# A change to a kernel

A Trainium2 kernel in Tile. Each change is traced through the code before it is run; then its result is given, and at the end why.

## The inputs

From the reference program:

~~~python
D_MODEL = 1024
BATCH = 1
SEQ = 512
DEPTH = 1
DEC_BATCH = 1
DEC_SEQ = 512
PAST_LEN = 128
N_MEM = 256
EPS = 1e-6
S5_WIDTH = D_MODEL // 2
S5_GROUP = 16
S5_GROUPS = S5_WIDTH // S5_GROUP
S5_STATE = 64
DIFF_HEADS = 4
DIFF_DH = D_MODEL // 16
DIFF_VDH = 2 * DIFF_DH
DIFF_QK_WIDTH = 2 * DIFF_HEADS * DIFF_DH
DIFF_WIDTH = DIFF_HEADS * DIFF_VDH
X_HEADS = 4
X_DH = D_MODEL // 8
X_WIDTH = X_HEADS * X_DH
BRANCH_WIDTH = D_MODEL // 2
N_BRANCH = 3
D_FF = -(-8 * D_MODEL // (3 * 256)) * 256
ROPE_THETA = 500000.0
ROPE_DIM = DIFF_DH // 4
Q_BLOCK = 128
IN_SPLITS = (S5_WIDTH,
             S5_WIDTH + DIFF_QK_WIDTH,
             S5_WIDTH + 2 * DIFF_QK_WIDTH,
             S5_WIDTH + 2 * DIFF_QK_WIDTH + DIFF_WIDTH,
             S5_WIDTH + 2 * DIFF_QK_WIDTH + DIFF_WIDTH + X_WIDTH)
IN_COLS = IN_SPLITS[-1] + N_BRANCH * D_MODEL
kernel_name = 'hybrid_s5_diffattn_memory_encoder'
~~~

The reference program's inputs, by name, type and shape:

~~~text
x_prompt: float32 [1, 512, 1024]
x_sample: float32 [1, 512, 1024]
mem_prompt: float32 [1, 256, 1024]
mem_sample: float32 [1, 256, 1024]
norm_mix: float32 [1, 1024]
norm_mem: float32 [1, 1024]
w_in: float32 [1, 1024, 5632]
s5_lambda_re: float32 [1, 2, 32, 64]
s5_lambda_im: float32 [1, 2, 32, 64]
s5_log_step: float32 [1, 2, 32]
s5_b_re: float32 [1, 2, 32, 64, 16]
s5_b_im: float32 [1, 2, 32, 64, 16]
s5_c_re: float32 [1, 2, 32, 16, 64]
s5_c_im: float32 [1, 2, 32, 16, 64]
s5_d: float32 [1, 512]
s5_w_glu: float32 [1, 512, 512]
s5_b_glu: float32 [1, 512]
diff_lambda_q1: float32 [1, 64]
diff_lambda_k1: float32 [1, 64]
diff_lambda_q2: float32 [1, 64]
diff_lambda_k2: float32 [1, 64]
diff_subln: float32 [1, 128]
w_mem_kv: float32 [1, 1024, 1024]
w_up: float32 [1, 3, 512, 1024]
w_out: float32 [1, 1024, 1024]
norm_ffn: float32 [1, 1024]
w_ffn_in: float32 [1, 1024, 5632]
w_ffn_out: float32 [1, 2816, 1024]
norm_final: float32 [1024]
~~~

## The kernel

This version passes the check below. Parts that the changes do not touch are left out, as marked.

~~~python
import math
from contextlib import ExitStack, contextmanager
import numpy as np
import concourse.bass as bass
import concourse.tile as tile
from concourse import mybir
from concourse._compat import with_exitstack
F32 = mybir.dt.float32
F32R = mybir.dt.float32r
I32 = mybir.dt.int32
AF = mybir.ActivationFunctionType
ALU = mybir.AluOpType
AX = mybir.AxisListType
PSUM = bass.MemoryType.PSUM
DRAM = bass.MemoryType.DRAM
P = 128
L = 512
DM = 1024
KD = DM // P
NS = 2
NT = NS * L
EPS = 1e-6
NMEM = 256
FF = 2816
KFF = FF // P
T = 8
NC = L // T
G = 32
VISITS = ((0, 0, 2), (1, 0, 3), (2, 0, 3), (3, 0, 4), (0, 2, 5), (1, 3, 6), (2, 3, 6), (3, 4, 7), (0, 5, 9), (1, 6, 9),
          (2, 6, 9), (3, 7, 9))
NPAIR = 9
NPREP = (16, 28)
NG = (7, 6, 3)
NWARM = 10
SCAN = (33, 40, 47, 53, 60)
ROUND = 12582912.0
# ... lines 37 to 39 left out
    def __init__(self, tc, eng):
        self.tc, self.eng, self.on = tc, eng, False
    def put(self, ins):
        if self.on:
            self.tc.keep_in_program_order(ins)
        return ins
    def matmul(self, *args, **kw):
        return self.put(self.eng.matmul(*args, **kw))
    def transpose(self, *args, **kw):
        return self.put(self.eng.transpose(*args, **kw))
@with_exitstack
def encoder(ctx: ExitStack, tc: tile.TileContext, a, out):
    nc = tc.nc
    V, S, PO, PE = nc.vector, nc.scalar, nc.gpsimd, InOrder(tc, nc.tensor)
    cst = ctx.enter_context(tc.tile_pool(name="cst", bufs=1))
    edge = ctx.enter_context(tc.tile_pool(name="edge", bufs=1, side="right"))
    pad_r = edge.tile([P, 248], F32, name="pad_r")
    V.memset(pad_r, 0.0)
    wp = ctx.enter_context(tc.tile_pool(name="wp", bufs=2))
    rp = ctx.enter_context(tc.tile_pool(name="rp", bufs=2))
    V.memset(rp.tile([P, 184], F32, name="pad_c", bufs=1), 0.0)
    pools = {}
    def open_tags(es, side=None, **tags):
        for tag, n in tags.items():
            pools[tag] = es.enter_context(tc.tile_pool(name=tag, bufs=n, side=side, reuse_waits="tile"))
    def open_banks(**tags):
        bank_es.close()
        for tag, n in tags.items():
            pools[tag] = bank_es.enter_context(tc.tile_pool(name=tag, bufs=n, space=PSUM, reuse_waits="tile"))
# ... lines 69 to 72 left out
    drp = ctx.enter_context(tc.tile_pool(name="drp", bufs=1, space=DRAM))
    def slot(tag, shape=(P, NT), dt=F32, name="sl"):
        return pools[tag].tile(list(shape), dt, tag=tag, name=name)
    def bank(tag="mm"):
        return pools[tag].tile([P, 512], F32, tag=tag, name="bk" + tag)
    def aux():
        return bank("tr")
    ident = cst.tile([P, P], F32, name="ident")
    vec = cst.tile([P, N_VEC], F32, name="vec")
    nc.scalar.dma_start(vec, a["vecs"])
    onec = cst.tile([P, 2], F32, name="onec")
    V.memset(onec, 1.0)
    V.memset(cst.tile([P, 8], F32, name="pad_l"), 0.0)
    epsc = cst.tile([P, 1], F32, name="epsc")
    S.activation(out=epsc, in_=onec[:, 0:1], func=AF.Sqrt)
    S.activation(out=epsc, in_=onec[:, 0:1], func=AF.Copy, scale=EPS)
    def vcol(name, i=0):
        o = VEC[name][0] + i
        return vec[:, o : o + 1]
    def split(hi, lo, src, scale=None):
        if scale is None:
            h = S.copy(hi, src)
            l_ = V.tensor_tensor(out=lo, in0=src, in1=hi.bitcast(F32), op=ALU.subtract)
        else:
            h = S.activation(out=hi, in_=src, func=AF.Copy, scale=scale)
            l_ = V.scalar_tensor_tensor(out=lo, in0=src, scalar=scale, in1=hi.bitcast(F32), op0=ALU.mult, op1=ALU.subtract)
        return h, l_
    last_w = last_s = None
    def weight(src, n=DM, tag=None):
        nonlocal last_w, last_s
        wf = wp.tile([P, DM], F32, tag="wf", name="wf")
        last_w = nc.sync.dma_start(wf[:, :n], src)
        wh, wl = (slot(tag, dt=F32R, name=n_) if tag else wp.tile([P, DM], F32R, tag=n_, name=n_) for n_ in ("wh", "wl"))
        last_s = split(wh[:, :n], wl[:, :n], wf[:, :n])
        return wh, wl
    last_mm = None
    def mm3(outs, wh, wl, xs, k, nk):
        nonlocal last_mm
        ws = slice(k * P, (k + 1) * P)
        for s, (xh, xl) in enumerate(xs):
            PE.matmul(outs[s], wh[:, ws], xh, start=(k == 0), stop=False)
            PE.matmul(outs[s], wh[:, ws], xl, start=False, stop=False)
        for s, (xh, xl) in enumerate(xs):
            last_mm = PE.matmul(outs[s], wl[:, ws], xh, start=False, stop=(k == nk - 1))
    def proj(src, hi, lo, nk=KD, seqs=(0, 1)):
        wh, wl = weight(src, nk * P)
        outs = []
        for s in seqs:
            cs = slice(s * L, (s + 1) * L)
            outs.append(bank())
            for k in range(nk):
                mm3(outs[-1:], wh, wl, [(hi[k][:, cs], lo[k][:, cs])], k, nk)
        return outs
    def sum_sq(acc, x_, first, n=L, eng=PO):
        if first:
            S.square(acc[:, :n], x_)
        else:
            sq = rp.tile([P, L], F32, tag="nsq", name="nsq", bufs=2)
            S.square(sq[:, :n], x_)
            eng.tensor_tensor(out=acc[:, :n], in0=acc[:, :n], in1=sq[:, :n], op=ALU.add)
    def new_acc():
        return rp.tile([P, L], F32, tag="acc", name="acc", bufs=2)
    def rstd(acc, n, nt=4):
        ss = aux()
        for t in range(nt):
            PE.matmul(ss[:, t : t + 1], acc[:, t * P : (t + 1) * P], onec[:, 0:1], start=(t == 0), stop=(t == nt - 1))
        return factor(ss, n, nt)
    def factor(ss, n, nt=4, bias=epsc):
        rs = rp.tile([P, 4], F32, tag="rs", name="rs", bufs=4)
        S.activation(out=rs[:, :nt], in_=ss[:, :nt], func=AF.Sqrt, scale=1.0 / n, bias=bias)
        V.reciprocal(rs[:, :nt], rs[:, :nt])
        bc = aux()
        for t in range(nt):
            PE.transpose(bc[:, t * P : (t + 1) * P], rs[:, t : t + 1].broadcast_to([P, P]), ident)
        return rs, bc
    open_banks(mm=4, tr=4)
    bD = drp.tile([3, 4, P, NT], F32, name="bD")
    gD = drp.tile([24, P, NT], F32, name="gD")
    mD = drp.tile([4, P, 2, L], F32, name="mD")
    yD = drp.tile([512, T, NS, NC], F32, name="yD")
    uD = drp.tile([512, T, NS, NC], F32, name="uD")
# ... lines 154 to 161 left out
    def mem_part(i):
        mt_ = slot("ld", [P, 2, L], name="mt")
        for j in range(2):
            nc.sync.dma_start(mt_[:, j], a["memT"][:, 2 * i + j, :])
            split(mh[i][:, j, :], ml[i][:, j, :], mt_[:, j, :], scale=vcol("norm_mem", 2 * i + j))
    last_sq = None
    def sums(src, tag="wb", ss=None, ts=range(4)):
        nonlocal last_sq
        if ss is None:
            ss = rp.tile([P, 4], F32, tag="ss", name="ss", bufs=3)
        for t in ts:
            tk = slot(tag, [P, DM], name="tk")
            nc.sync.dma_start(tk, src[t])
            last_sq = S.activation(out=tk, in_=tk, func=AF.Square, accum_out=ss[:, t : t + 1])
        return ss
    xt = [slot("su", [P, KD, L], name="xt0"), [slot("wb", [P, 2, L], name="xt1") for _ in range(4)]]
    xt = [[xt[0][:, k] for k in range(KD)], [xt[1][k // 2][:, k % 2] for k in range(KD)], xt[0], xt[1]]
    def x_load(s, ts=range(4)):
        for i in ts:
            nc.sync.dma_start(xt[2][:, 2 * i : 2 * i + 2] if s == 0 else xt[3][i], a["xT"][s, :, 2 * i : 2 * i + 2, :])
    def x_norm(s, bc, ks):
        cs = slice(s * L, (s + 1) * L)
        for k in ks:
            x_ = xt[s][k]
            V.scalar_tensor_tensor(out=x_, in0=x_, scalar=vcol("norm_mix", k), in1=bc, op0=ALU.mult, op1=ALU.mult)
            S.copy(xh[k][:, cs], x_)
            V.tensor_tensor(out=xl[k][:, cs], in0=x_, in1=xh[k].bitcast(F32)[:, cs], op=ALU.subtract)
# ... lines 189 to 208 left out
    def mem_v(c, w):
        wh, wl = w
        if c == 0:
            ob.extend(bank() for _ in range(4))
        for im in [(i,) for i in range(4)] if c == 3 else [range(4)]:
            for n, (x_, w_) in enumerate(((mhk, wh), (mlk, wh), (mhk, wl))):
                for kt in (2 * c, 2 * c + 1):
                    wsl = slice((kt % 2) * L, (kt % 2) * L + L)
                    for i in im:
                        PE.matmul(ob[i], x_[kt][:, i * P : (i + 1) * P], w_[:, wsl], start=(kt == 0 and n == 0),
                                  stop=(kt == KD - 1 and n == 2))
    def queued():
        return tc.issue_after(last_w.ins)
    @contextmanager
    def yielding(sp):
        with tc.issue_after(sp[0].ins), tc.issue_after(sp[1].ins):
            yield
    idle = aux()
    for _ in range(NWARM):
        PE.matmul(idle[:, :P], pad_r[:, :P], pad_r[:, :P], start=True, stop=True)
    wf = wp.tile([P, DM], F32, tag="wf", name="wf")
    wh, wl = (wp.tile([P, DM], F32R, tag=n_, name=n_) for n_ in ("wh", "wl"))
# ... lines 231 to 269 left out
        _, bc = factor(ss1, DM)
# ... lines 271 to 295 left out
    def x_of(k, s):
        return xh[k][:, s * L : (s + 1) * L], xl[k][:, s * L : (s + 1) * L]
# ... lines 298 to 310 left out
    def behind():
        return tc.issue_after(last_mm.ins)
    def gates(n):
        for _ in range(n):
            t = next(todo)
            o = proj(a["w_in"][20 + t], xh, xl)
            gt = slot("ld", name="gt")
            for s in range(NS):
                cs = slice(s * L, (s + 1) * L)
                S.activation(out=gt[:, cs], in_=o[s], func=AF.Tanh, scale=0.5)
            nc.sync.dma_start(gD[t], gt)
    next(s5)
    gates(NG[0])
    next(s5)
    gates(NG[1] + 1 - len(SCAN))
    for i in range(len(SCAN)):
        if i:
            gates(1)
# ... lines 329 to 336 left out
    rpp = res_.enter_context(tc.tile_pool(name="rope", bufs=1, side="right", reuse_waits="tile"))
    rope = []
    for nm in ("c", "s"):
        r_ = rpp.tile([P, L], F32, tag=f"r{nm}", name=f"r{nm}")
# ... lines 341 to 344 left out
    wD = {(m, p): drp.tile([P, n, 2, P], F32, name=f"wD{m}_{p}") for m, p, n in pieces if n}
    def raw_in(raw, m, p, whole=True):
        f = slice(2 * p * P, (2 * p + 2) * P)
        nc.sync.dma_start(raw[:, 1:3], a["w_fo"][m, :, f].rearrange("p (a n) -> p a n", n=P))
        if whole:
            return nc.sync.dma_start(raw[:, 0::3], a["w_fo"][m + 4, :, f].rearrange("p (a n) -> p a n", n=P))
        f = slice((2 * p + 1) * P, (2 * p + 2) * P)
        return nc.sync.dma_start(raw[:, 3], a["w_fo"][m + 4, :, f])
    def raw_sums(raw):
        a21, a11, a12, a22 = (raw[:, i] for i in range(4))
        PO.tensor_tensor(out=a22, in0=a21, in1=a22, op=ALU.add)
        PO.tensor_tensor(out=a21, in0=a11, in1=a21, op=ALU.subtract)
        PO.tensor_tensor(out=a11, in0=a22, in1=a11, op=ALU.subtract)
        return PO.tensor_tensor(out=a12, in0=a12, in1=a11, op=ALU.subtract)
    def prepare(es_, todo_):
        pq = es_.enter_context(tc.tile_pool(name="pq", bufs=1, side="right", reuse_waits="tile"))
        raws = []
        def load():
            if len(raws) < len(todo_):
                raws.append(pq.tile([P, 4, P], F32, tag="raw", name="raw", bufs=4))
                with queued():
                    raw_in(raws[-1], *todo_[len(raws) - 1][:2])
        def part(n_, j, w_):
            m, p, _ = todo_[n_]
            k = w_.shape[1]
            hl = pq.tile([P, k, 2, P], F32R, tag=f"hl{k}", name="hl", bufs=k // 2)
            split(hl[:, :, 0], hl[:, :, 1], w_, scale=0.5)
            nc.sync.dma_start(wD[m, p][:, j : j + k], hl.bitcast(F32))
        for _ in range(3):
            load()
        yield
        for n_, (m, p, k) in enumerate(todo_):
            load()
            if k == 7:
                part(n_, 4, raws[n_][:, 1:4])
            if k == 7 or n_ == 0:
                raw_sums(raws[n_])
                yield
            part(n_, 0, raws[n_])
            if n_ + 1 < len(todo_) and todo_[n_ + 1][2] == 4:
                raw_sums(raws[n_ + 1])
            yield
    def half_piece(behind_=()):
        with ExitStack() as es_:
            for i_ in behind_:
                es_.enter_context(tc.issue_after(i_.ins))
            return next(prep, None)
# ... lines 392 to 395 left out
    for t in range(4):
# ... lines 397 to 402 left out
        V.tensor_tensor(out=ut, in0=ut, in1=yt, op=ALU.mult)
        S.activation(out=ut, in_=ut, func=AF.Tanh, scale=math.sqrt(2.0 / math.pi))
        V.scalar_tensor_tensor(out=yt, in0=ut, scalar=1.0, in1=yt, op0=ALU.add, op1=ALU.mult)
        for s in range(NS):
            split(*(z_[t][:, s * L : (s + 1) * L].rearrange("p (j c) -> p j c", j=T) for z_ in (zh, zl)), yt[:, :, s, :], scale=0.5)
        zs.append(yt)
    gates(NG[2])
    with behind():
        mrs = cst.tile([P, 4], F32, name="mrs")
# ... lines 412 to 415 left out
    bh = rp.tile([P, 4], F32, tag="bh", name="bh")
    V.tensor_scalar_mul(bh, vec[:, VEC["s5_b_glu"][0] : VEC["s5_b_glu"][0] + 4], 0.5)
    for t in range(4):
        o = proj(a["w_glu"][t], zh, zl, 4)
        sg = slot("zt", name="sg")
        for s in range(NS):
            S.activation(out=sg[:, s * L : (s + 1) * L], in_=o[s], func=AF.Tanh, scale=0.5, bias=bh[:, t : t + 1])
        for s in range(NS):
            g_ = sg[:, s * L : (s + 1) * L].rearrange("p (j c) -> p j c", j=T)
# ... lines 425 to 428 left out
    def softmax_parts(pool, col, sc, n, scale, nm, sums=None, bufs=2):
        nonlocal last_x
        nb = col.tile([P, 1], F32, tag=nm + "nb", name="nb")
        V.tensor_reduce(out=nb, in_=sc, axis=AX.X, op=ALU.max, negate=True)
        if scale != 1.0:
            V.tensor_scalar_mul(nb, nb, scale)
        e = pool.tile([P, n], F32, tag=nm + "e", name="e", bufs=bufs)
        sm = col.tile([P, 1], F32, tag=nm + "s", name="sm") if sums is None else sums
        last_x = S.activation(out=e, in_=sc, func=AF.Exp, bias=nb, scale=scale, accum_out=sm)
        if sums is not None:
            return e, sm
        r = col.tile([P, 1], F32, tag=nm + "r", name="r")
# ... lines 441 to 445 left out
    g04 = cst.tile([P, 1], F32, name="g04")
    V.tensor_scalar_mul(g04, vcol("diff_subln"), 0.5 * (1.0 - LAMBDA_INIT))
    mkh, mkl, mvh, mvl = [], [], [], []
    def memory(i):
# ... lines 450 to 452 left out
        if i < 2:
            V.tensor_tensor(out=mt_, in0=mt_, in1=mbc.unsqueeze(1).broadcast_to([P, 2, L]), op=ALU.mult)
            split(th, tl, mt_)
        else:
            for j in range(2):
                split(th[:, j], tl[:, j], mt_[:, j], scale=mrs[:, 2 * i - 4 + j : 2 * i - 3 + j])
        if i < 2:
            mkh.extend(th[:, j] for j in range(2))
# ... lines 461 to 466 left out
    open_banks(mm=2, sc=3, tr=2, oo=1)
    open_tags(phase, xT=1, xr=2)
    xa = phase.enter_context(tc.tile_pool(name="xa", bufs=2, reuse_waits="tile"))
    xcol = phase.enter_context(tc.tile_pool(name="xcol", bufs=2, reuse_waits="tile"))
    pes = ExitStack()
    prep = prepare(pes, pieces[: NPREP[0]])
    next(prep)
    queue = []
    owed = 0
    def fill(n):
        nonlocal owed
        owed += n
        while owed > 0 and queue:
            r = next(queue[0], None)
            if r is None:
                queue.pop(0)
            else:
                owed -= r
        if not queue:
            owed = 0
    def finish(g):
        while any(g is g_ for g_ in queue):
            fill(1)
    def units(src, hi, lo, use, nk=KD):
        wh, wl = weight(src, nk * P)
        for s in range(NS):
            cs = slice(s * L, (s + 1) * L)
            o = bank()
            for k in range(nk):
                mm3([o], wh, wl, [(hi[k][:, cs], lo[k][:, cs])], k, nk)
                if k == nk - 1:
                    use(s, o)
                if k % 2 == 1:
                    yield 6
    def gate_units():
        t = next(todo)
        gt = slot("ld", name="gt")
        def use(s, o):
            S.activation(out=gt[:, s * L : (s + 1) * L], in_=o, func=AF.Tanh, scale=0.5)
        yield from units(a["w_in"][20 + t], xh, xl, use)
        nc.sync.dma_start(gD[t], gt)
    def v_units(hf, res):
        ws = [weight(a["w_v"][hf, c]) for c in range(2)]
        for s in range(NS):
            vh, vl = (slot("v2" if hf == 1 and s == 0 else "v", [P, 4, 256], F32R, n_) for n_ in ("vh", "vl"))
            for i2 in range(2):
                ob = bank()
                for kt in range(KD):
                    wh, wl = ws[kt // 4]
                    wsl = slice(kt % 4 * 256, kt % 4 * 256 + 256)
                    for i in range(2):
                        dst = ob[:, i * 256 : i * 256 + 256]
                        tk = slice(s * L + (2 * i2 + i) * P, s * L + (2 * i2 + i + 1) * P)
                        PE.matmul(dst, xh[kt][:, tk], wh[:, wsl], start=(kt == 0 and i == 0), stop=False)
                        PE.matmul(dst, xh[kt][:, tk], wl[:, wsl], start=False, stop=False)
                        PE.matmul(dst, xl[kt][:, tk], wh[:, wsl], start=False, stop=(kt == KD - 1 and i == 1))
                    if kt == KD - 1:
                        split(*(v_[:, 2 * i2 : 2 * i2 + 2, :].rearrange("p t n -> p (t n)") for v_ in (vh, vl)), ob)
                    if kt % 2 == 1:
                        yield 6
            res.append((vh, vl))
    qs, qs_in = {}, []
    def xq_units(h):
        def use(s, o):
            qs[h, s] = tuple(xa.tile([P, L], F32R, tag=n_, name=n_, bufs=3) for n_ in ("qh", "ql"))
            qs_in[:] = split(*qs[h, s], o)
        return units(a["w_in"][16 + h], xh, xl, use)
    v0, v1, dq0 = [], [], {}
    for _ in xq_units(0):
# ... lines 536 to 539 left out
    lp = phase.enter_context(tc.tile_pool(name="lam", bufs=1, reuse_waits="tile"))
# ... lines 541 to 543 left out
    ld = lp.tile([P, 2], F32, tag="ld", name="ld", bufs=1)
    V.tensor_reduce(out=ld, in_=lv[:, 0:2, :], axis=AX.X, op=ALU.add)
    le = exp_small(nc, lp, ld, 2)
    nlam = cst.tile([P, 1], F32, name="nlam")
    V.tensor_scalar(out=nlam, in0=le[:, 1:2], scalar1=1.0, scalar2=-LAMBDA_INIT, op0=ALU.mult, op1=ALU.add)
    V.tensor_tensor(out=nlam, in0=nlam, in1=le[:, 0:1], op=ALU.subtract)
    xq = {h: xq_units(h) for h in range(1, 4)}
    queue += [xq[1], gate_units(), xq[2], xq[3], v_units(0, v0), gate_units(), units(a["w_in"][4], xh, xl, dq0.__setitem__)]
    PE.on = True
    steps = [(h, s, lt) for h in range(4) for s in range(NS) for lt in range(4)]
    pT, xe, xr_ = {}, {}, {}
    xD = drp.tile([8, 4, 32, 4, 2 * P], F32, name="xD")
    AHEAD = 2
    for i in range(-AHEAD, len(steps) + 4):
        if i + AHEAD < len(steps):
            h, s, lt = steps[i + AHEAD]
            if h and s == lt == 0:
                finish(xq[h])
            ms = slice(s * NMEM, (s + 1) * NMEM)
            qh, ql = (q_[:, lt * P : (lt + 1) * P] for q_ in qs[h, s])
            sc = bank("sc")
            PE.matmul(sc[:, :NMEM], qh, mkh[h][:, ms], start=True, stop=False)
            PE.matmul(sc[:, :NMEM], qh, mkl[h][:, ms], start=False, stop=False)
            PE.matmul(sc[:, :NMEM], ql, mkh[h][:, ms], start=False, stop=True)
            e, r = softmax_parts(xa, xcol, sc[:, :NMEM], NMEM, P ** -0.5, "x", bufs=2)
            V.tensor_scalar_mul(e, e, r)
            if lt == 0:
                xe[h, s] = xa.tile([P, 4, 2, 4, 32], F32, tag="eT", name="eT", bufs=2)
            last_e = last_x, V.transpose(xe[h, s].rearrange("p c j t q -> p j c t q")[:, :, :, lt, :], e)
            if lt == 3:
                raw = xr_[h, s] = slot("xr", [P, 4, 2 * P], F32R, "xpTl")
                eT = xe.pop((h, s))
                dst = xD[2 * h + s]
                for g in range(4):
                    nc.sync.dma_start(dst[:, :, g].rearrange("c k n -> k c n"),
                                      eT[32 * g : 32 * g + 32].rearrange("k c j t q -> k c (j t q)"))
                nc.sync.dma_start(raw.bitcast(F32), dst.rearrange("c k g n -> (c k) g n"))
        fill(9 if i == 0 else 5)
        fill(5)
        if 5 <= i < len(steps) + 3 and steps[i - 3][2] == 3:
            h, s, _ = steps[i - 3]
            lo, hi = xr_.pop((h, s)), slot("xT", [P, 4, 2 * P], F32R, "xpTh")
            split(hi, lo, lo.bitcast(F32))
            pT[h, s] = tuple(t_.rearrange("p g (j n) -> p j g n", j=2) for t_ in (hi, lo))
        if i > 5 and steps[i - 4][2] == 3:
            h, s, _ = steps[i - 4]
            pTh, pTl = pT.pop((h, s))
            oo = bank("oo")
            hs = slice(h * P, (h + 1) * P)
            for j in range(2):
                PE.matmul(oo, mvh[s][:, j, hs], pTh[:, j], start=(j == 0), stop=False)
                PE.matmul(oo, mvh[s][:, j, hs], pTl[:, j], start=False, stop=False)
                PE.matmul(oo, mvl[s][:, j, hs], pTh[:, j], start=False, stop=(j == 1))
            osb = xa.tile([P, L], F32, tag="osb", name="xosb", bufs=1)
            S.copy(osb.rearrange("p (t g q) -> p g t q", t=4, q=32), oo.rearrange("p (g t q) -> p g t q", t=4, q=32))
            nc.sync.dma_start(bD[2, h, :, s * L : (s + 1) * L], osb)
        if i <= len(steps):
            half_piece(last_e)
    while queue:
        fill(6)
    assert next(prep, None) is None
    pes.close()
    phase.close()
    open_banks(mm=2, sc=2, tr=1, oo=1)
    open_tags(phase, v2=2, qk=12, pL=3, pH=1)
    aes = ExitStack()
    ap_ = aes.enter_context(tc.tile_pool(name="att", bufs=2, reuse_waits="tile"))
    acol = aes.enter_context(tc.tile_pool(name="acol", bufs=2, reuse_waits="tile"))
    mask = [(i + 8) if i < 8 else (i - 8 if i < 16 else i) for i in range(32)]
    MAPS = (slice(0, 64), slice(64, P))
    turned, turn_no = [], 0
    def settle(upto=None):
        while turned and (upto is None or turned[0][0] <= upto):
            turned.pop(0)[1]()
    def rotated(is_q):
        hl = tuple(slot("qk", [P, NT], F32R, n_) for n_ in ("rh", "rl"))
        def use(s, o):
            settle()
            hi, lo = (t_[:, s * L : (s + 1) * L] for t_ in hl)
            t1 = ap_.tile([P, L], F32, tag="t1", name="t1", bufs=1)
            V.tensor_tensor(out=t1, in0=o, in1=rope[0], op=ALU.mult)
            t2 = ap_.tile([P, L], F32, tag="t2", name="t2", bufs=1)
            V.stream_shuffle(t2, o, mask)
            PO.tensor_tensor(out=t2, in0=t2, in1=rope[1], op=ALU.mult)
            PO.tensor_tensor(out=t1, in0=t1, in1=t2, op=ALU.add)
            turned.append((turn_no, lambda: split(hi, lo, t1, scale=0.125 if is_q else None)))
        return hl, use
    qk = {}
    def qk_units(h, is_q):
        qk[h, is_q], use = rotated(is_q)
        yield from units(a["w_in"][(4 if is_q else 8) + h], xh, xl, use)
    mg = [None] * KD
    mgh, mgl = [None] * KD, [None] * KD
    def merge_load(n, t):
        yt = slot("ld", name="yt")
        nc.sync.dma_start(yt, bD[n, t])
        return yt
    def merge_split(b, n, t, tag, yt):
        h_, l_ = (slot(tag, [P, NT], F32R, f"{n_}{t}") for n_ in ("yh", "yl"))
        split(h_, l_, yt, scale=(0.125, None, 0.5)[n])
        b[0][t], b[1][t] = h_, l_
    def merge_units(n, b, m, first=False, last=False):
        gt = slot("ld", name="gl")
        nc.sync.dma_start(gt, gD[n * KD + m])
        if first:
            mg[m] = slot("mg", name=f"mg{m}")
        def use(s, o):
            cs = slice(s * L, (s + 1) * L)
            dst = mg[m] if first else gt
            V.scalar_tensor_tensor(out=dst[:, cs], in0=gt[:, cs], scalar=1.0, in1=o, op0=ALU.add, op1=ALU.mult)
        yield from units(a["w_up"][n, m], *b, use, 4)
        if not first:
            PO.tensor_tensor(out=mg[m], in0=mg[m], in1=gt, op=ALU.add)
        if last:
            mgh[m] = slot("ms", [P, NT], F32R, f"mgh{m}")
            mgl[m] = slot("ms", [P, NT], F32R, f"mgl{m}")
            split(mgh[m], mgl[m], mg[m])
    mes, zes = ExitStack(), ExitStack()
    b0, b1, b2 = (([None] * 4, [None] * 4) for _ in range(3))
    b2_in = []
    b1_in = []
    def merges():
        res_.close()
        xp_es.close()
        open_tags(mes, side="right", mg=8, y=8)
        for m in range(KD):
            yield from merge_units(0, b0, m, first=True)
            if 3 <= m < 7:
                with tc.issue_after(last_s[0].ins):
                    merge_split(b2, 2, m - 3, "y", b2_in[m - 3])
            if 2 <= m < 6:
                b2_in.append(merge_load(2, m - 2))
        for m in range(KD):
            yield from merge_units(2, b2, m)
            if m == 2:
                open_tags(zes, side="right", z=4)
            if m in (2, 3):
                merge_split(b1, 1, m - 2, "z", merge_load(1, m - 2))
            elif m in (4, 5):
                b1_in.append(merge_load(1, m - 2))
    qk[0, True], use = rotated(True)
    for s in range(NS):
        use(s, dq0[s])
    for g_ in (qk_units(0, False), qk_units(1, True)):
        for _ in g_:
            pass
    dk = {h: qk_units(h, False) for h in range(1, 4)}
    v1_ = v_units(1, v1)
    queue += [gate_units(), dk[1], qk_units(2, True), gate_units(), dk[2], v1_, qk_units(3, True), gate_units(), dk[3],
              gate_units(), merges()]
    s0, ss, osb = {}, {}, {}
    pl, ods = {}, {}
    eD = drp.tile([16, 4, 32, 4, 2 * P], F32, name="eD")
    def scores(i):
        nonlocal last_e
        h, s, qt = steps[i]
        cs = slice(s * L, (s + 1) * L)
        if h and s == qt == 0:
            finish(dk[h])
        if s == qt == 0:
            settle()
        if qt == 0:
            s0[h, s] = acol.tile([P, 4], F32, tag="s0", name="s0", bufs=3)
        (qh, ql), (kh, kl) = qk[h, True], qk[h, False]
        sc = [pools["sc"].tile([P, 2, L], F32, tag="sc", name="bksc") for _ in range(2)]
        for t in range(2):
            qs_ = slice(s * L + (qt + t) * P, s * L + (qt + t + 1) * P)
            for q_, k_ in ((qh, kh), (qh, kl), (ql, kh)):
                for mp, rows in enumerate(MAPS):
                    PE.matmul(sc[t][:, mp], q_[rows, qs_], k_[rows, cs], start=(k_ is kh and q_ is qh), stop=(q_ is ql))
        eT = ap_.tile([P, 4, 4, 2, 32], F32, tag="eT", name="eT", bufs=1)
        for t in range(2):
            nb = acol.tile([P, 2], F32, tag="dnb", name="nb")
            V.tensor_reduce(out=nb, in_=sc[t], axis=AX.X, op=ALU.max, negate=True)
            e0, e1 = (ap_.tile([P, L], F32, tag=f"d{mp}e", name="e", bufs=2 - mp) for mp in range(2))
            sm0, sm1 = s0[h, s][:, qt + t : qt + t + 1], acol.tile([P, 1], F32, tag="ds", name="sm")
            S.activation(out=e0, in_=sc[t][:, 0], func=AF.Exp, bias=nb[:, 0:1], accum_out=sm0)
            last_x = S.activation(out=e1, in_=sc[t][:, 1], func=AF.Exp, bias=nb[:, 1:2], accum_out=sm1)
            r1 = acol.tile([P, 1], F32, tag="dr", name="r")
# ... lines 723 to 731 left out
    def turn(u):
        lo, hi = pl[u], slot("pH", [P, 4, 2 * P], F32R, "pH")
        split(hi, lo, lo.bitcast(F32))
        pT[u] = tuple(t_.rearrange("p g (j n) -> p j g n", j=4) for t_ in (hi, lo))
    def outputs(u):
        h, s, qt = steps[2 * u]
        if h == 2 and s == 0:
            finish(v1_)
        vh, vl = (v1 if h >= 2 else v0)[s]
        vs = slice((h % 2) * P, (h % 2) * P + P)
        pH, pL = pT.pop(u)
        if qt == 0:
            ods[h, s] = bank("oo")
            osb[h, s] = rp.tile([P, L], F32, tag="nsq", name="osb", bufs=2)
        cs = slice(qt * P, (qt + 2) * P)
        od = ods[h, s][:, cs]
        for j in range(4):
            PE.matmul(od, vh[:, j, vs], pH[:, j, :], start=(j == qt == 0), stop=False)
            PE.matmul(od, vh[:, j, vs], pL[:, j, :], start=False, stop=False)
            PE.matmul(od, vl[:, j, vs], pH[:, j, :], start=False, stop=(j == 3 and qt == 2))
        if qt == 2:
            for a_ in range(2):
# ... lines 754 to 756 left out
    def squares(i):
        h, s, _ = steps[i]
        tr = aux()
        ss[h, s] = rp.tile([P, 4], F32, tag="ss", name="ss", bufs=3)
        for t in range(4):
            PE.transpose(tr[:, t * P : (t + 1) * P], osb[h, s][:, t * P : (t + 1) * P], ident)
        sq = new_acc()
        for t in range(4):
            S.activation(out=sq[:, t * P : (t + 1) * P], in_=tr[:, t * P : (t + 1) * P], func=AF.Square,
                         accum_out=ss[h, s][:, t : t + 1])
        V.scalar_tensor_tensor(out=s0[h, s], in0=s0[h, s], scalar=EPS * P, in1=s0[h, s], op0=ALU.mult, op1=ALU.mult)
        V.tensor_tensor(out=ss[h, s], in0=ss[h, s], in1=s0[h, s], op=ALU.add)
    def normed(i):
        h, s, _ = steps[i]
        _, bc = factor(ss[h, s], P, bias=0.0)
        V.scalar_tensor_tensor(out=osb[h, s], in0=osb[h, s], scalar=g04, in1=bc, op0=ALU.mult, op1=ALU.mult)
        nc.sync.dma_start(bD[1, h, :, s * L : (s + 1) * L], osb[h, s])
    n, first = len(steps), {}
    for i in range(-1, n + 4):
        if i % 2 and i + 1 < n:
            scores(i + 1)
        fill(10 if i < n - 1 else 16)
        settle(turn_no - 2)
        turn_no += 1
        fill(10)
        settle(turn_no - 2)
        turn_no += 1
        if i % 2 and 2 < i <= n + 1:
            outputs(i // 2 - 1)
        if i % 2 == 0 and 1 < i <= n:
            turn(i // 2 - 1)
        if 2 < i <= n + 2 and steps[i - 3][2] == 3:
            squares(i - 3)
        if i > 3 and steps[i - 4][2] == 3:
            normed(i - 4)
        if i in (17, 19, 21, 23):
            t = (0, 1, 3, 2)[(i - 17) // 2]
            with yielding(last_e):
                merge_split(b0, 0, t, "v" if t == 3 else "qk", first[t])
        if i in (15, 17, 19, 21):
            t = (0, 1, 3, 2)[(i - 15) // 2]
            first[t] = merge_load(0, t)
    aes.close()
    while queue:
        fill(24)
    assert next(todo, None) is None
    PE.on = False
    phase.close()
    ves.close()
    open_banks(mm=6, tr=2)
# ... lines 807 to 811 left out
    for m in range(KD):
        for _ in merge_units(1, b1, m, last=True):
            pass
    zes.close()
# ... lines 816 to 820 left out
    aps = aes.enter_context(tc.tile_pool(name="ffs", bufs=1, side="right", reuse_waits="tile"))
    ses = ExitStack()
    open_tags(ses, side="right", x1=4, xr=2, ts=1)
    x1D = drp.tile([KD, P, NT], F32, name="x1D")
    x1 = {}
    accs = [new_acc() for _ in range(NS)]
    def out_tile(m, s, w):
        cs = slice(s * L, (s + 1) * L)
        xr = slot("xr", [P, L], name="xr")
        nc.sync.dma_start(xr, a["xT"][s, :, m, :])
        ps = bank()
        for k in range(KD):
            mm3([ps], w[0], w[1], [(mgh[k][:, cs], mgl[k][:, cs])], k, KD)
        V.tensor_tensor(out=x1[m][:, cs], in0=ps, in1=xr, op=ALU.add)
        nc.sync.dma_start(x1D[m, :, cs], x1[m][:, cs])
        sum_sq(accs[s], x1[m][:, cs], m == 0)
    last_p = None
    def quad_sums(xa_, xb_, tag="ts", third=PO):
        nonlocal last_p
        b11, b12, b21, b22 = xa_[:, 0:L], xa_[:, L:NT], xb_[:, 0:L], xb_[:, L:NT]
        t_ = slot(tag, [P, 4, L], name="ts")
        V.tensor_tensor(out=t_[:, 0], in0=b12, in1=b11, op=ALU.subtract)
        last_p = third.tensor_tensor(out=t_[:, 2], in0=b22, in1=b12, op=ALU.subtract)
        V.tensor_tensor(out=t_[:, 1], in0=b22, in1=t_[:, 0], op=ALU.subtract)
        V.tensor_tensor(out=t_[:, 3], in0=b21, in1=t_[:, 1], op=ALU.subtract)
        return t_
    def quad_room(i):
        j = i // 2 % 2
        return slot(f"th{j}", [P, 7, L], F32R, "th"), slot(f"tl{j}", [P, 7, L], F32R, "tl")
    last_q = None
    def quad_split(i, xa_, xb_, t_):
        nonlocal last_q
        th, tl = quad_room(i)
        split(th[:, 0], tl[:, 0], xa_[:, 0:L])
        split(th[:, 1:3].rearrange("p a n -> p (a n)"), tl[:, 1:3].rearrange("p a n -> p (a n)"), xb_)
        split(th[:, 3:5], tl[:, 3:5], t_[:, 0:2])
        last_q = split(th[:, 5:7], tl[:, 5:7], t_[:, 2:4])
        return th, tl
    def operands(i, third=PO):
        xa_, xb_ = x1[i], x1[i + 4]
        S.activation(out=xa_, in_=xa_, func=AF.Copy, scale=vcol("norm_ffn", i))
        V.tensor_scalar_mul(xb_, xb_, vcol("norm_ffn", i + 4))
        return quad_split(i, xa_, xb_, quad_sums(xa_, xb_, third=third))
    H = 4 * P
    last_ws = None
    def weights4(i):
        nonlocal last_w, last_ws
        a1, a2 = (wp.tile([P, DM], F32, tag="wf", name="wf") for _ in range(2))
# ... lines 869 to 871 left out
        def sp(pool, src, sfx, *names):
            n = len(names) * H
            nonlocal last_s
            wh, wl = (pool.tile([P, DM], F32R, tag=t_ + sfx, name=t_, bufs=2) for t_ in ("wh", "wl"))
            last_s = split(wh[:, :n], wl[:, :n], src)
            for j, nm in enumerate(names):
                res[nm] = (wh[:, j * H : (j + 1) * H], wl[:, j * H : (j + 1) * H])
# ... lines 879 to 912 left out
    last_d = PO.tensor_copy(rp.tile([P, 4], F32, tag="rs", name="mark", bufs=4)[:, :1], ops[-1][1].bitcast(F32)[:, 6, L - 1 :])
    ses.close()
    ap2 = phase.enter_context(tc.tile_pool(name="ffn", bufs=1, reuse_waits="tile"))
    fes = ExitStack()
    aD = [drp.tile([P, NT], F32, name=f"aD{i}") for i in range(KFF)]
    def product(ps, w, o, ks=range(4)):
        wh, wl = w
        for k in ks:
            th, tl = ops[k]
            ws_ = slice(k * P, (k + 1) * P)
            PE.matmul(ps, wh[:, ws_], th[:, o], start=(k == 0), stop=False)
            PE.matmul(ps, wh[:, ws_], tl[:, o], start=False, stop=False)
            PE.matmul(ps, wl[:, ws_], th[:, o], start=False, stop=(k == 3))
    SEVEN = (("A11", 0), ("S2", 4), ("A12", 1), ("S3", 5), ("S1", 3), ("A22", 6), ("S4", 2))
# ... lines 927 to 949 left out
    def summed(tag, p_, other, bufs=1):
        nonlocal last_sum
        t_ = (rp if tag == "nsq" else ap2).tile([P, L], F32, tag=tag, name=tag, bufs=bufs)
        last_sum = V.tensor_tensor(out=t_, in0=p_, in1=other, op=ALU.add)
        return t_
    def quadrants(ps, p0, other=("up", "gf")):
        nonlocal last_c
        p1 = ap2.tile([P, L], F32, tag="p1", name="p1")
        last_c = S.copy(p1, p0)
        u2 = summed("u2", next(ps), p1)
        c11 = summed("gf", next(ps), p1, 2)
        u3 = summed("u3", next(ps), u2)
        p5 = next(ps)
        u4 = summed("p1", p5, u2)
        c22 = summed("up", p5, u3, 2)
        c21 = summed(other[0], next(ps), u3, 2)
        return c11, summed(other[1], next(ps), u4, 2), c21, c22
    def act_pair(p, tag="ts", third=PO):
        xa_, xb_ = slot("ld", name="fa"), slot("ld", name="fb")
        nc.sync.dma_start(xa_, aD[2 * p])
        nc.sync.dma_start(xb_, aD[2 * p + 1])
        return xa_, xb_, quad_sums(xa_, xb_, tag, third)
    def all7(i):
        wg = weights4(i)
        with yielding(last_q):
            w = next(wg)
        with tc.issue_after(last_p.ins if i > 1 else last_d.ins):
            for _ in wg:
                pass
        return w
    nxt_w, last_t = res0, None
    for i in range(KFF):
# ... lines 982 to 1001 left out
        ac = ap2.tile([P, NT], F32, tag="ac", name="ac")
        def activate(s, gf, up):
            nonlocal last_t
            cs = slice(s * L, (s + 1) * L)
            V.tensor_tensor(out=gf, in0=gf, in1=accs[s], op=ALU.mult)
            last_t = S.activation(out=ac[:, cs], in_=gf, func=AF.Tanh, scale=0.5)
            PO.tensor_tensor(out=up, in0=up, in1=accs[s], op=ALU.mult)
            V.scalar_tensor_tensor(out=ac[:, cs], in0=ac[:, cs], scalar=1.0, in1=gf, op0=ALU.add, op1=ALU.mult)
            V.tensor_tensor(out=ac[:, cs], in0=ac[:, cs], in1=up, op=ALU.mult)
# ... lines 1011 to 1031 left out
    def pair_in():
        pairs.append(quad_split(len(pairs), *act_pair(len(pairs))))
    nb = KFF - 2 * NPAIR
    kept, lasts = [], []
    def last_rows(m):
        return a["w_fo"][m, :, 2 * NPAIR * P :]
    def keep(n):
        if not kept:
            lasts.extend(quad_room(NPAIR + 1))
        for _ in range(n):
            i = len(kept)
            if i % 2 == 0:
                lasts[2:] = [slot("ld", [P, 2, L], name="fw")]
            k0, k1, raw = lasts
            with queued():
                nc.sync.dma_start(raw[:, i % 2], last_rows(i))
            kept.append((k0[:, i - 1], k1[:, i - 1], raw[:, i % 2]) if i else raw[:, 0])
    n_w, last_7, last_h, last_r = 0, None, None, None
    def w_room(n):
        nonlocal n_w
        n_w += 1
        tag = ("wf", "wf", "wh", "wl", "wh", "wl")[n_w % 6]
        return wp.tile([P, DM], F32R, tag=tag, name="w7")[:, : n * 2 * P].rearrange("p (j h c) -> p j h c", h=2, c=P)
# ... lines 1055 to 1086 left out
    n_p, held = 0, []
# ... lines 1088 to 1159 left out
    PE.on = False
    def ones(ss, sq, n, start=False, stop=False):
        for t in range(n // P):
            PE.matmul(ss[:, t : t + 1], sq[:, t * P : (t + 1) * P], onec[:, 0:1], start=(start and t == 0),
                      stop=(stop and t == n // P - 1))
    def column_sums(acc, n):
        ss = aux()
        ones(ss, acc, n, True, True)
        return ss
    def scaled(m, c0, n):
        S.activation(out=y[m][:, c0 : c0 + n], in_=y[m][:, c0 : c0 + n], func=AF.Copy, scale=vcol("norm_final", m))
# ... lines 1171 to 1197 left out
    for c, n in ((0, L), (L, L // 2), (L + L // 2, L // 2)):
        acc = new_acc()
        for m in range(KD):
            if c == 0:
                if m == 0:
                    wh, wl = (wp.tile([P, DM], F32R, tag=n_, name=n_) for n_ in ("wh", "wl"))
# ... lines 1204 to 1223 left out
            sq = rp.tile([P, L], F32, tag="nsq", name="nsq", bufs=2)
# ... lines 1225 to 1238 left out
LAMBDA_INIT = 0.8 - 0.6 * math.exp(-0.3 * 0)
VEC = {}
N_VEC = 0
# ... lines 1242 to 1245 left out
def exp_small(nc, pool, x, n):
    V = nc.vector
    def tl(nm):
        return pool.tile([P, n], F32, tag=f"ex{n}{nm}", name="ex" + nm, bufs=1)
# ... lines 1250 to 1264 left out
def s5_gen(k):
    tc, nc, a, slot, aux, drp, ident = k.tc, k.nc, k.a, k.slot, k.aux, k.drp, k.ident
    V, S, PO, PE = nc.vector, nc.scalar, nc.gpsimd, nc.tensor
    st, pre, rt = ExitStack(), ExitStack(), ExitStack()
    k.open_tags(st, su=1)
    sp = st.enter_context(tc.tile_pool(name="s5", bufs=1, reuse_waits="tile"))
    cp = rt.enter_context(tc.tile_pool(name="s5c", bufs=1, side="right", reuse_waits="tile"))
    V.memset(cp.tile([P, 64], F32, name="pad_s"), 0.0)
    k.open_tags(rt, side="right", it=3, wb=6)
    k.open_tags(pre, mem=5)
    pp = pre.enter_context(tc.tile_pool(name="s5p", bufs=1, reuse_waits="tile"))
    yield
    lr, li, ls = (pp.tile([P, G], F32, tag="m_" + n_, name=n_) for n_ in ("lr", "li", "ls"))
# ... lines 1278 to 1280 left out
    def sm(nm, n=G):
        return pp.tile([P, n], F32, tag="m_" + nm, name=nm)
# ... lines 1283 to 1287 left out
    E = sm("E")
# ... lines 1289 to 1317 left out
    pr = pp.tile([P, 9, G], F32, name="pr")
    pi = pp.tile([P, 9, G], F32, name="pi")
# ... lines 1320 to 1324 left out
    V.scalar_tensor_tensor(out=pi[:, 1, :], in0=E, scalar=1.0, in1=sn, op0=ALU.add, op1=ALU.mult)
    def cmul(eng, outr, outi, ar, ai, br, bi, t1, t2):
        eng.tensor_tensor(out=t1, in0=ar, in1=br, op=ALU.mult)
        eng.tensor_tensor(out=t2, in0=ai, in1=bi, op=ALU.mult)
        eng.tensor_tensor(out=outr, in0=t1, in1=t2, op=ALU.subtract)
        eng.tensor_tensor(out=t1, in0=ar, in1=bi, op=ALU.mult)
        eng.tensor_tensor(out=t2, in0=ai, in1=br, op=ALU.mult)
        eng.tensor_tensor(out=outi, in0=t1, in1=t2, op=ALU.add)
    ta, tb = (pp.tile([P, 512], F32, name=n_) for n_ in ("ta", "tb"))
# ... lines 1334 to 1351 left out
    br, bi = pp.tile([P, G, 16], F32, name="br"), pp.tile([P, G, 16], F32, name="bi")
    cr, cn = cp.tile([P, G, 16], F32, name="cr"), cp.tile([P, G, 16], F32, name="cn")
# ... lines 1354 to 1359 left out
    b_r, b_i = cp.tile([P, G, 16], F32, name="b_r"), cp.tile([P, G, 16], F32, name="b_i")
# ... lines 1361 to 1363 left out
    qr, qi = cp.tile([P, 8, G], F32, name="qr"), cp.tile([P, 8, G], F32, name="qi")
    xr_, xi_ = cp.tile([P, 8, G], F32, name="xr_"), cp.tile([P, 8, G], F32, name="xi_")
# ... lines 1366 to 1370 left out
    l8r = sp.tile([P, 2, G, NS], F32, name="l8r")
    l8i = sp.tile([P, 2, G, NS], F32, name="l8i")
# ... lines 1373 to 1378 left out
    def by_group(v, o):
        return v[:, 8 * o : 8 * o + 8, :].unsqueeze(2).broadcast_to(sh4)
    def by_token(v, o):
        return v[:, :, 8 * o : 8 * o + 8].rearrange("p e g -> p g e").unsqueeze(3).broadcast_to(sh4)
    def cprod(tag, ar, ai, xr, xi, sub):
        tiles = [slot(tag, [P, 8, 8 if sub else 9, 16], name=n_) for n_ in ("cxr", "cxi")]
        for o_, x1, x2, op in ((tiles[0], ar, ai, ALU.subtract if sub else ALU.add), (tiles[1], ai, ar, ALU.add if sub else ALU.subtract)):
            o_ = o_[:, :, 0:8, :]
            t1 = slot(tag, sh4, name="ct1")
            V.tensor_tensor(out=t1, in0=x1, in1=xr, op=ALU.mult)
            V.tensor_tensor(out=o_, in0=x2, in1=xi, op=ALU.mult)
            V.tensor_tensor(out=o_, in0=t1, in1=o_, op=op)
        return tiles
    def input_weights(o):
        res = []
        for w_ in cprod("it", by_group(b_r, o), by_group(b_i, o), by_token(qr, o), by_token(qi, o), True):
            w_ = w_.rearrange("p g e h -> p (g e h)")
            t_ = slot("wb", [P, 8 * P], name="wb")
            for g4 in range(2):
                tr = aux()
                for g in range(4):
                    PE.transpose(tr[:, g * P : (g + 1) * P], w_[:, (4 * g4 + g) * P : (4 * g4 + g + 1) * P], ident)
                S.copy(t_[:, g4 * 512 : g4 * 512 + 512], tr)
            res.append(t_)
        return res
    wbs = [input_weights(o) for o in range(3)]
    yield
    gD = drp.tile([G, 16, 15, 16], F32, name="gD5")
    cD = drp.tile([4, 2, P, 8, 144], F32, name="cD")
    l48 = cp.tile([P, 2, 8, 48], F32, name="l48")
    PO.memset(l48, 0.0)
    V.memset(cp.tile([P, 160], F32, name="pad_s"), 0.0)
    def output_weights(o):
# ... lines 1412 to 1430 left out
        for g4, kp in enumerate(kps):
            gk = cp.tile([112, 2, 144], F32, tag="gk", name="gk", bufs=2)
# ... lines 1433 to 1447 left out
    ss = st.enter_context(tc.tile_pool(name="s5s", bufs=1, reuse_waits="tile"))
    st_t = ss.tile([P, 2, G, NS, NC], F32, name="st")
# ... lines 1450 to 1468 left out
    for i in range(2, NC):
        p_ = sp.tile([P, 2, G * NS], F32, tag="p_", name="p_")
        q_ = sp.tile([P, 2, G * NS], F32, tag="q_", name="q_")
# ... lines 1472 to 1481 left out
    def kernels_in(o):
        w_ = slot("ow", [P, 8, P], name="w_")
        gv = gD[8 * o : 8 * o + 8].rearrange("g h t q -> h g (t q)")
        for j in range(8):
            nc.sync.dma_start(w_[j * 16 : (j + 1) * 16], gv[:, :, (7 - j) * 16 : (7 - j) * 16 + 128])
        return w_
    def c_in(o):
        c_r, c_n = (slot("oc", [P, 8, 144], name=n_) for n_ in ("c_r", "c_n"))
        nc.sync.dma_start(c_r, cD[o, 0])
        nc.sync.dma_start(c_n, cD[o, 1])
        return c_r, c_n
# ... lines 1493 to 1523 left out
def _tok(x):
    return x.reshape(NC, T, *x.shape[1:]).swapaxes(0, 1).reshape(L, *x.shape[1:])
def _mtiles(w):
    K, M = w.shape
    return np.ascontiguousarray(w.reshape(K // P, P, M // P, P).transpose(2, 1, 0, 3)).reshape(M // P, P, K)
def _moving(w, kc):
    K, N = w.shape
    return np.ascontiguousarray(w.reshape(K // (P * kc), kc, P, N).transpose(0, 2, 1, 3)).reshape(K // (P * kc), P, kc * N)
def _cols(v):
    return v.reshape(-1, P).T
def _rope():
    inv = (1.0 / (500000.0 ** (np.arange(0, 16, 2, dtype=np.float64) / 16.0))).astype(np.float32)
    ang = (np.arange(L, dtype=np.float32)[:, None] * inv[None, :]).astype(np.float64)
    cos, sin = _tok(np.cos(ang)), _tok(np.sin(ang))
    c, s = np.ones((P, L)), np.zeros((P, L))
    for b in (0, 64):
        c[b : b + 8], c[b + 8 : b + 16] = cos.T, cos.T
        s[b : b + 8], s[b + 8 : b + 16] = -sin.T, sin.T
    c, s = c.astype(np.float32), s.astype(np.float32)
    return {"rope_c": c, "rope_s": s}
# ... lines 1544 to 1582 left out
def unlayout(o):
    y = o.transpose(0, 3, 2, 1).reshape(NS, T, NC, DM).swapaxes(1, 2).reshape(NS, 1, L, DM)
    return np.ascontiguousarray(y[0]), np.ascontiguousarray(y[1])
def kernel(**inputs):
    import concourse.bacc as bacc
    from concourse.bass_utils import run_bass_kernel_spmd
    arrays = {"in_" + k_: v_ for k_, v_ in layout(inputs).items()}
    nc = bacc.Bacc("TRN2", target_bir_lowering=False, num_devices=1, dynamic_dma_scratch_size=1024)
    a = {k_[3:]: nc.dram_tensor(k_, v_.shape, F32, kind="ExternalInput").ap() for k_, v_ in arrays.items()}
    out = nc.dram_tensor("out_y", (NS, P, KD, L), F32, kind="ExternalOutput").ap()
    with tile.TileContext(nc, schedule_with_timeline_sim=True) as tc:
        encoder(tc, a, out)
    r = run_bass_kernel_spmd(nc, [arrays], core_ids=[0])
    return unlayout(r.results[0]["out_y"])
~~~

## The check

Each version is built for the chip and then run in the instruction-level simulator with its race detector on. The run must end, and the outputs must be finite and agree with the reference within bounds. A version can fail by a data race, a semaphore race, a deadlock, NaN or inf, wrong values, a read of memory that it has not written, or a refusal by the build. The simulator fills memory that was never written with NaN and refuses most reads of bytes that still belong to an earlier tile. Tile gives a tile its slot at its first write; tiles of one tag take their slots in the order in which the code first writes them, while other ready work may be reordered; a deadlock over slots is found when the kernel is built.

## Change 1, to the kernel above

~~~diff
--- before.py
+++ after.py
@@ -554,7 +554,7 @@
     pT, xe, xr_ = {}, {}, {}
     xD = drp.tile([8, 4, 32, 4, 2 * P], F32, name="xD")
     AHEAD = 2
-    for i in range(-AHEAD, len(steps) + 4):
+    for i in range(-AHEAD, len(steps) + 5):
         if i + AHEAD < len(steps):
             h, s, lt = steps[i + AHEAD]
             if h and s == lt == 0:
@@ -580,13 +580,13 @@
                 nc.sync.dma_start(raw.bitcast(F32), dst.rearrange("c k g n -> (c k) g n"))
         fill(9 if i == 0 else 5)
         fill(5)
-        if 5 <= i < len(steps) + 3 and steps[i - 3][2] == 3:
-            h, s, _ = steps[i - 3]
+        if 6 <= i < len(steps) + 4 and steps[i - 4][2] == 3:
+            h, s, _ = steps[i - 4]
             lo, hi = xr_.pop((h, s)), slot("xT", [P, 4, 2 * P], F32R, "xpTh")
             split(hi, lo, lo.bitcast(F32))
             pT[h, s] = tuple(t_.rearrange("p g (j n) -> p j g n", j=2) for t_ in (hi, lo))
-        if i > 5 and steps[i - 4][2] == 3:
-            h, s, _ = steps[i - 4]
+        if i > 6 and steps[i - 5][2] == 3:
+            h, s, _ = steps[i - 5]
             pTh, pTl = pT.pop((h, s))
             oo = bank("oo")
             hs = slice(h * P, (h + 1) * P)
@@ -612,10 +612,10 @@
     mask = [(i + 8) if i < 8 else (i - 8 if i < 16 else i) for i in range(32)]
     MAPS = (slice(0, 64), slice(64, P))
     turned, turn_no = [], 0
-    def settle(upto=None):
-        while turned and (upto is None or turned[0][0] <= upto):
-            turned.pop(0)[1]()
-    def rotated(is_q):
+    def settle(upto=None, head=4):
+        while turned and (turned[0][0] <= upto if upto is not None else any(t_[1] <= head for t_ in turned)):
+            turned.pop(0)[2]()
+    def rotated(h, is_q):
         hl = tuple(slot("qk", [P, NT], F32R, n_) for n_ in ("rh", "rl"))
         def use(s, o):
             settle()
@@ -626,11 +626,11 @@
             V.stream_shuffle(t2, o, mask)
             PO.tensor_tensor(out=t2, in0=t2, in1=rope[1], op=ALU.mult)
             PO.tensor_tensor(out=t1, in0=t1, in1=t2, op=ALU.add)
-            turned.append((turn_no, lambda: split(hi, lo, t1, scale=0.125 if is_q else None)))
+            turned.append((turn_no, h, lambda: split(hi, lo, t1, scale=0.125 if is_q else None)))
         return hl, use
     qk = {}
     def qk_units(h, is_q):
-        qk[h, is_q], use = rotated(is_q)
+        qk[h, is_q], use = rotated(h, is_q)
         yield from units(a["w_in"][(4 if is_q else 8) + h], xh, xl, use)
     mg = [None] * KD
     mgh, mgl = [None] * KD, [None] * KD
@@ -681,7 +681,7 @@
                 merge_split(b1, 1, m - 2, "z", merge_load(1, m - 2))
             elif m in (4, 5):
                 b1_in.append(merge_load(1, m - 2))
-    qk[0, True], use = rotated(True)
+    qk[0, True], use = rotated(0, True)
     for s in range(NS):
         use(s, dq0[s])
     for g_ in (qk_units(0, False), qk_units(1, True)):
@@ -689,7 +689,7 @@
             pass
     dk = {h: qk_units(h, False) for h in range(1, 4)}
     v1_ = v_units(1, v1)
-    queue += [gate_units(), dk[1], qk_units(2, True), gate_units(), dk[2], v1_, qk_units(3, True), gate_units(), dk[3],
+    queue += [dk[1], gate_units(), qk_units(2, True), dk[2], qk_units(3, True), v1_, gate_units(), dk[3], gate_units(),
               gate_units(), merges()]
     s0, ss, osb = {}, {}, {}
     pl, ods = {}, {}
@@ -701,7 +701,7 @@
         if h and s == qt == 0:
             finish(dk[h])
         if s == qt == 0:
-            settle()
+            settle(head=h)
         if qt == 0:
             s0[h, s] = acol.tile([P, 4], F32, tag="s0", name="s0", bufs=3)
         (qh, ql), (kh, kl) = qk[h, True], qk[h, False]
~~~

### Trace

Step 1. The hunks, in order.
- Hunk 1: the cross-attention loop ends at `len(steps) + 5` instead of `+ 4`.
- Hunk 2: the `xT` split moves from `steps[i - 3]` to `steps[i - 4]`, and the `oo` matmuls from `i - 4` to `i - 5`. Touched: tags `xr` (2), `xT` (1), bank `oo` (1), dict `pT`.
- Hunk 3: `settle` gets `head=4`. Entries of `turned` become triples, and `rotated` takes `h`.
- Hunk 4: the append carries `h`, and `qk_units` passes it.
- Hunk 5: `rotated(0, True)`.
- Hunk 6: the queue order changes. Touched: tags `qk` (12), `ld`, `v`, `v2`, the weight tags.
- Hunk 7: `scores` calls `settle(head=h)`.

Step 2. Indices of hunks 1 and 2. `len(steps)` is 32. Number the (h, s) pairs m = 0..7, each ending at step 4m+3. The split runs at i = 4m+7 and the matmuls at i = 4m+8. First trip: split at i=7 (`6 <= 7`), matmuls at i=8 (`8 > 6`). Middle, m=3: 19 and 20. Last, m=7: 35 and 36. The guard `i < 36` admits 35, and the range now ends at 36. At i=36 the split guard stops `steps[32]` being read, and the matmul reads `steps[31]`. Every `pT.pop` follows its store, and none is left over.

Step 3. Does the delay overrun `xr`, with 2 slots? Tile m is written at `lt == 3`, where i+2 = 4m+3, so i = 4m+1. Tile m+2 reuses the slot at i = 4m+9. The last reader of tile m, `PE.matmul(oo, mvh[s][:, j, hs], pTl[:, j], ...)`, is at i = 4m+8. The margin is one trip, and the reader stands earlier in the code, so the reload waits on something already emitted. `xT` has one slot: written at 4m+7, read at 4m+8, rewritten at 4m+11. `oo` has one bank, copied out in the same trip that fills it.

Step 4. Does the extra trip disturb anything else? `half_piece` is guarded by `i <= len(steps)`, so `prepare` is advanced as often as before, and `assert next(prep, None) is None` sees the same count. The extra `fill` calls add 10 of demand. `fill` pops an exhausted generator and zeroes `owed` on an empty queue. The range of score trips is unchanged, so `qh`/`ql` lifetimes do not grow.

Step 5. Is the new `settle` well formed? With `upto` given it pops the front while its turn is old enough. Otherwise it pops while any entry has head ≤ `head`. Heads are 0..3, so the default 4 empties the list, and the `settle()` inside `use` acts as before. Index `[2]` is the lambda in the new triple. Each `use` empties the list before writing `t1` (`bufs=1`), so at most one entry is pending and its `t1` is never overwritten before the split.

Step 6. Can a score read a `qk` half whose split is still pending? Before the loop, q0, k0 and q1 run, leaving only q1 with s=1 pending at turn 0. `scores(0)` calls `settle(head=0)`, which leaves it. k0's halves were already split when q1's `use` calls settled. At i=0, `settle(turn_no - 2)` with `turn_no` 2 pops the entry, long before `scores(8)`. For later heads, `finish(dk[h])` precedes `settle(head=h)`, which flushes anything with head ≤ h. The queue has q2 ahead of dk2 and q3 ahead of dk3, so the q half is finished too. No reader gets ahead of its writer.

Step 7. Is the new queue complete? It holds dk1, dk2, dk3, q2, q3, v1, four gates and merges, as before. The count of gates is still four, so `assert next(todo, None) is None` is unaffected.

Step 8. Does q3, now earlier, demand a `qk` slot too soon? A `units` generator costs 48 and `v_units` costs 96. Cumulative ends: dk1 48, gate 96, q2 144, dk2 192, q3 240, v1 336, gate 384, dk3 432, gates 480 and 528. Demand after trip i is 20(i+2). q0, k0, q1, k1, q2, k2 fill all 12 slots. q3 needs two freed by head 0, whose last reader is `scores(6)` at i=5. q3's first `use` comes once demand passes 210, in the second fill of i=9, and its split is later still. Head 0's reads are emitted well before, so there is no PE-order cycle through `mm` banks and `t1`.

Step 9. The remaining `qk` tiles. Heads 0 and 1 free 8 slots, the last at `scores(14)`, i=13. The takers are q3, the `merge_split` of i=17, that of i=19, and dk3. dk3's `use(0)` comes past demand 402, at i=19, and its deferred split falls at i=20. That is four pairs, 8 slots. The `qk` split at i=23 needs head 2, last read by `scores(22)` at i=21. The i=21 split uses `v`. dk3 is done (432 against 480 after i=22) before `scores(24)` at i=23. The supply holds.

Step 10. Does v1 move? Before: gate, k1, q2, gate, k2 is 240. Now: dk1, gate, q2, dk2, q3 is also 240. v1's writes into `v` and `v2`, and their timing against `outputs`, are unchanged. It ends at 336, ahead of `finish(v1_)` at i=19. Merges still start at 528, after every user of `rope` and `xh`, so the closings of `res_` and `xp_es` keep their place.

Step 11. Gate tiles in `ld`. One gate now runs over 336..384, writing `gt` first past demand 354, at i=16, while the `merge_load` of i=15 is live until i=17. The old order had the same overlap with the gate of 384..432 at i=19. The bufs line for `ld` is left out, but `merges` holds two `b1_in` loads while later units take `gl`, so three exist. One `gt` and one `yt` fit.

Step 12. Weight rings: each generator loads its weights at its start, after the previous generator's matmuls are emitted. v1 takes both `wh`/`wl` slots after q3's last matmuls, and the gate behind it loads after v1's last. Waits point backward in the code. The hidden parts of `scores` and `outputs` are not guessed at.

Step 13. Weighing. No step produced a fault. The riskiest accesses are q3's earlier claim on `qk`, closed by `scores(6)` being emitted at i=5 against a first split after i=9, and the `xr` reload at 4m+9, closed by the `pTl` matmul at 4m+8. The forecast is that the version passes.

Verdict before the run: it passes the check (chance of passing: 88 in 100).

### Result

The version passed the check. It also gave the right result on a Trainium2 chip.

## Why change 1 passed

A near version deadlocked:

~~~text
DeadlockException: Deadlock detected!
Tile vh_5903 (needed by I-6002, InstTensorCopy from kernel.py::94) is waiting for a slot of tag 'v' of pool 'v' (bufs=4); all of that tag's slots are held by vh_4365, vh_4616, vl_4366, vl_4617.
Tile bkmm_6139 (needed by I-6140, InstMatmult from kernel.py::47) is waiting for a slot of tag 'mm' of pool 'mm' (bufs=2); all of that tag's slots are held by bkmm_5905, bkmm_6004.
Tile wf_6746 (needed by I-6747, InstDMACopy from kernel.py::104) is waiting for a slot of tag 'wf' (without tag= or offset=, a tile's tag is its name) of pool 'wp' (bufs=2); all of that tag's slots are held by wf_6426, wf_6583.
[cut]
~~~

From that version to this one:

~~~diff
--- before.py
+++ after.py
@@ -690,5 +690,5 @@
     dk = {h: qk_units(h, False) for h in range(1, 4)}
     v1_ = v_units(1, v1)
-    queue += [dk[1], gate_units(), qk_units(2, True), v1_, dk[2], qk_units(3, True), gate_units(), dk[3], gate_units(),
+    queue += [dk[1], gate_units(), qk_units(2, True), dk[2], qk_units(3, True), v1_, gate_units(), dk[3], gate_units(),
               gate_units(), merges()]
     s0, ss, osb = {}, {}, {}
~~~

The rule, which comes from the code and the Tile message: a slot of tag `v` is free only after its holder's last reader, and `PE.on = True` keeps the matmuls in written order. `v0` holds all four slots. `v1` puts `s == 0` in `v2`, but its `s == 1` pair needs the slots of `v0[0]`. Those are last read by `PE.matmul(od, vl[:, j, vs], pH[:, j, :], ...)` in `outputs(5)`, written at i=13.

Ahead of `v1_` this version queues `dk[1]`, a gate, `qk_units(2, True)`, `dk[2]` and `qk_units(3, True)`: 240. The first `split` of `v1`'s second sequence comes once demand passes 240 + 66 = 306. Demand is 300 after i=13, so it lands in the first fill of i=14, after `outputs(5)`.

The near version put `v1_` after 144, so the split comes past 210, in the second fill of i=9. `vh_5903` then waits for `vh_4365` or its fellows. Its `mm` bank stays unread, and `bkmm_6139` finds both banks held by `bkmm_5905` and `bkmm_6004`. PE then likely never reaches `outputs(5)`, the reader that would free the slot. The `wf_6746` wait likely follows from this.

In the kernel before the change, `v1_` also stood after 240, which protected it.

The trace in hindsight. Step 10 carried the decisive fact: 240 in both orders, so `v1` does not move. It closed by sameness, naming neither `outputs(5)` at i=13 nor the split at i=14, and step 13 ranked `qk` and `xr` as riskiest instead.

Step 6 is false at "At i=0, `settle(turn_no - 2)` with `turn_no` 2 pops the entry": `dk[1]`'s fourth unit starts past demand 18, in the second fill of i=-1, and its `use(0)` calls `settle()`, which pops q1's entry there.

Step 11 inferred the size of `ld` from later use, since its line is left out; the build settles that it suffices.

To carry over. When a queue of interleaved work is reordered, recount for each moved producer the trip of its first write to a full tag against the trip in which the old holder's last in-order reader is written.
